# A change to a kernel

A Trainium2 kernel in raw Bass. Each change is traced through the code before it is run; then its result is given, and at the end why.

## The inputs

From the reference program:

~~~python
D_MODEL = 1024
BATCH = 1
SEQ = 1024
DEPTH = 1
N_MIXERS = 2
N_CONV_LAYERS = (DEPTH + N_MIXERS - 1) // N_MIXERS
N_ATTN_LAYERS = DEPTH // N_MIXERS
CONV_KERNEL = 31
CONV_EXPAND = 2
HEAD_DIM = 128
HEADS_PER_GROUP = D_MODEL // HEAD_DIM
DILATED_GROUPS = ((128, 1), (512, 4), (2048, 16))
N_GROUPS = len(DILATED_GROUPS)
N_TOTAL_HEADS = N_GROUPS * HEADS_PER_GROUP
GROUP_WIDTH = HEADS_PER_GROUP * HEAD_DIM
QKV_WIDTH = N_GROUPS * 3 * GROUP_WIDTH
BLOCK = 128
ALIBI_MAX = 8.0
D_FF = 2816
FFN_KERNEL = 3
EPS = 1e-6
kernel_name = "hybrid_conformer_dilated_attn_convffn"
_drawn_inputs = setup_inputs
def setup_inputs(seed: int = 0) -> dict:
    key = jax.random.key(seed)
    ks = jax.random.split(key, 24)
    f32 = jnp.float32
    nrm = lambda k, shape, scale: jax.random.normal(k, shape, f32) * scale
    D, Lc, La = D_MODEL, N_CONV_LAYERS, N_ATTN_LAYERS
    return {
        "x": jax.random.normal(ks[0], (BATCH, SEQ, D), f32),
        "norm_mix": 1.0 + nrm(ks[1], (DEPTH, D), 0.02),
        "norm_ffn": 1.0 + nrm(ks[2], (DEPTH, D), 0.02),
        "cm_w_in": nrm(ks[3], (Lc, D, CONV_EXPAND * D), D ** -0.5),
        "cm_b_in": nrm(ks[4], (Lc, CONV_EXPAND * D), 0.02),
        "cm_dw": nrm(ks[5], (Lc, CONV_KERNEL, D), CONV_KERNEL ** -0.5),
        "cm_dw_b": nrm(ks[6], (Lc, D), 0.02),
        "cm_ln_g": 1.0 + nrm(ks[7], (Lc, D), 0.02),
        "cm_ln_b": nrm(ks[8], (Lc, D), 0.02),
        "cm_w_out": nrm(ks[9], (Lc, D, D), D ** -0.5),
        "cm_b_out": nrm(ks[10], (Lc, D), 0.02),
        "at_w_qkv": nrm(ks[11], (La, D, QKV_WIDTH), D ** -0.5),
        "at_q_norm": 1.0 + nrm(ks[12], (La, N_TOTAL_HEADS, HEAD_DIM), 0.02),
        "at_k_norm": 1.0 + nrm(ks[13], (La, N_TOTAL_HEADS, HEAD_DIM), 0.02),
        "at_w_out": nrm(ks[14], (La, GROUP_WIDTH, D), GROUP_WIDTH ** -0.5),
        "ff_w_up": nrm(ks[15], (DEPTH, D, 2 * D_FF), D ** -0.5),
        "ff_dw": nrm(ks[16], (DEPTH, FFN_KERNEL, 2 * D_FF), FFN_KERNEL ** -0.5),
        "ff_dw_b": nrm(ks[17], (DEPTH, 2 * D_FF), 0.02),
        "ff_w_down": nrm(ks[18], (DEPTH, D_FF, D), D_FF ** -0.5),
    }
def setup_inputs(seed=0):
    import zlib
    import numpy as np
    out = dict(_drawn_inputs(seed))
    spreads = {}
    factors = {'norm_mix': 4.163,
     'norm_ffn': 4.129,
     'cm_b_in': 4.276,
     'cm_ln_g': 4.179,
     'cm_ln_b': 5.058,
     'cm_b_out': 3.004,
     'ff_dw_b': 4.381,
     'cm_dw_b': 5.21}
    for name, (base, spread) in spreads.items():
        noise = np.random.default_rng([zlib.crc32(name.encode()), seed]).standard_normal(out[name].shape)
        drawn = base * np.exp(spread * noise) if base else spread * noise
        out[name] = __import__('jax').numpy.asarray(drawn.astype(out[name].dtype))
    for name, factor in factors.items():
        out[name] = (out[name] * factor).astype(out[name].dtype)
    return out
~~~

## The kernel

This version passes the check below. Parts that the changes do not touch are left out, as marked.

~~~python
from contextlib import ExitStack
import concourse.bass as bass
from concourse import mybir
F32 = mybir.dt.float32
F32R = mybir.dt.float32r
ALU = mybir.AluOpType
ACT = mybir.ActivationFunctionType
P = 128
EPS = 1e-6
HI, LO = 0, 1
def conformer_ffn(nc, x, norm_mix, norm_ffn, w_in, b_in, dw, dw_b, ln_g, ln_b, w_out, b_out,
                  w_up, ff_dw, ff_dw_b, w_down, out):
    SEQ, D = x.shape
    KT = D // P
    HALF = 512
    NH = SEQ // HALF
    TH = HALF // P
    NT = SEQ // P
    TAPS = dw.shape[0]
    PAD = TAPS - 1
    FFK = ff_dw.shape[0]
    FF = w_down.shape[0]
    NP = FF // P
# ... lines 24 to 33 stand in the diff
    w_in_v = w_in.rearrange("(k p) n -> p k n", p=P)
    w_out_v = w_out.rearrange("(k p) n -> p k n", p=P)
    w_up_v = w_up.rearrange("(k p) n -> p k n", p=P)
    w_down_v = w_down.rearrange("(k p) n -> p k n", p=P)
    ctx = ExitStack()
    with ctx:
        def sb(name, shape, dt=F32):
            return ctx.enter_context(nc.sbuf_tensor(name, shape, dt))
        def sem(name):
            return ctx.enter_context(nc.semaphore(name))
        ITEM = KT * 2 * P
        W = PAD + HALF
        work_at = nc.sbuf_base + -nc.sbuf_base % 32
        work = sb("work", [P, 14336])
        hT = sb("hT", [P, NH, 2, KT, HALF], F32R)
        u_all = sb("u_all", [P, NH * KT * W])
        raw = sb("raw", [P, 2, ITEM])
        wsp = sb("wsp", [P, 2, 2, ITEM], F32R)
        cols = sb("cols", [P, 480])
# ... lines 53 to 59 stand in the diff
            size = 4
            for n in shape[1:]:
                size *= n
            assert byte + size <= 14336 * 4
            return nc.alloc_sbuf_tensor_at(name, shape, dt, offset=work_at + byte)
# ... lines 65 to 84 stand in the diff
            return raw[:, n % 2, :].rearrange("p (k g c) -> p k g c", k=KT, g=2)
        def wtile(slot, part, k, g):
            o = (k * 2 + g) * P
            return wsp[:, slot, part, o:o + P]
        C_DW, C_FF = 0, TAPS * KT
        C_NMIX = C_FF + (FFK + 1) * 2 * NP
        C_NFFN, C_BIN, C_DWB, C_LNG, C_LNB = (C_NMIX + KT * n for n in (1, 2, 4, 5, 6))
        NCOLS = C_LNB + KT
        assert NCOLS == 480
        def col(n):
            return cols[:, n:n + 1]
        ssq, rms, rrms, eps = small[:, 0:NT], small[:, 8:16], small[:, 16:24], small[:, 24:25]
        ps = ctx.enter_context(nc.psum_tensor("ps", [P, 8, HALF], F32))
        B_G, B_A, B_CONV, B_T, B_DOWN = 0, 2, 4, 4, 4
        B_MEAN, B_VAR = (6, 3), (7, 2)
        B_UPG, B_UPV, B_LOOP = 0, 1, 2
# ... lines 101 to 108 left out
        raw_hi, raw_lo = sem("raw_hi"), sem("raw_lo")
        squared, rms_ready, rrms_ready, diag_ready = (
            sem("squared"), sem("rms_ready"), sem("rrms_ready"), sem("diag_ready"))
        turned, h_hi, h_lo = sem("turned"), sem("h_hi"), sem("h_lo")
        g_done, a_done, sig_done, glu_done = sem("g_done"), sem("a_done"), sem("sig_done"), sem("glu_done")
        tap_done = [sem("tap_done0"), sem("tap_done1")]
        conv_joined, prod_ready, pool_tap = sem("conv_joined"), sem("prod_ready"), sem("pool_tap")
        mean_done, centred, sq_done, var_added, std_done, rstd_done, scaled = (
            sem("mean_done"), sem("centred"), sem("sq_done"), sem("var_added"), sem("std_done"),
            sem("rstd_done"), sem("scaled"))
        z_hi, z_full, z_lo = sem("z_hi"), sem("z_full"), sem("z_lo")
        out_read, out_done, x2_done = sem("out_read"), sem("out_done"), sem("x2_done")
        upg_done, upv_done, down_done, added = sem("upg_done"), sem("upv_done"), sem("down_done"), sem("added")
        g_first, g_second, g_taps, v_first, v_second, v_taps = (
# ... lines 123 to 131 stand in the diff
        F1 = last0 + 5
        I_FFN = (F0, F1)
        I_END = F1 + 2 + 3 * (NQ - 1)
        def item_ready(eng, n):
            eng.wait_ge(raw_loaded[n % 2], (n // 2 + 1) * 32)
        unit_at, taps_at, n_joined = {}, [0, 0], 0
        for units in CHAINS:
            if len(units) == 2:
                for i in range(2):
                    taps_at[i] += TAPS
                    unit_at[units[i]] = (tap_done[i], taps_at[i])
            else:
                taps_at = [taps_at[0] + (TAPS + 1) // 2, taps_at[1] + TAPS // 2]
                n_joined += 1
# ... lines 146 to 156 stand in the diff
            def load_pair(par, w, c, gap):
                for g in range(2):
                    sp.dma_start(raw_pair(par)[:, :, g, :], w[:, :, bass.ds(c + g * gap, P)]).then_inc(
                        raw_loaded[par % 2], 16)
            def load_in(par, c):
                sp.dma_start(raw_pair(par)[:, :, 0, :], w_in_v[:, :, bass.ds(c * P + D, P)]).then_inc(raw_loaded[par % 2], 16)
                sp.dma_start(raw_pair(par)[:, :, 1, :], w_in_v[:, :, bass.ds(c * P, P)]).then_inc(raw_loaded[par % 2], 16)
# ... lines 164 to 173 left out
            def raw_free(n):
                sp.wait_ge(raw_lo, n - 1)
            for t in range(TH):
                sp.dma_start(x_in[:, t, :], x_v[t]).then_inc(x_loaded[t], 16)
            load_in(0, 0)
            for t in range(TH, NT):
                sp.dma_start(x_in[:, t, :], x_v[t]).then_inc(x_loaded[t], 16)
            load_in(1, 1)
            with sp.Fori(0, (KT - 2) // 2) as i:
# ... lines 183 to 188 stand in the diff
                             b_out[:, c * 512:(c + 1) * 512]).then_inc(raw_loaded[I_BOUT % 2], 16)
# ... lines 190 to 198 stand in the diff
                    raw_free(F + p)
                    load_pair(F + p, w_up_v, p * P, FF)
                if h == 1:
                    sp.wait_ge(added, NQ * TH)
                    for t in range(TH):
                        sp.dma_start(out_v[t], x2[0][:, t, :]).then_inc(stored, 16)
# ... lines 205 to 231 left out
        def _(pool):
# ... lines 233 to 239 left out
            nc.gpsimd.memset(u[0][:, :, 0:PAD], 0.0).then_inc(pad_ready, 1)
            def split_lo(n, lo, src, hi):
                pool.wait_ge(raw_hi, n + 1)
                nc.gpsimd.tensor_tensor(lo, src, hi.bitcast(F32), ALU.subtract).then_inc(raw_lo, 1)
            def split_slot(n, par, slot):
# ... lines 245 to 296 stand in the diff
        @block.scalar
        def _(a):
# ... lines 299 to 315 left out
            def split_hi(n, dst, src=None):
                item_ready(a, n)
                src = raw[:, n % 2, :] if src is None else src
                nc.scalar.activation(dst, src, ACT.Copy).then_inc(raw_hi, 1)
            def square(n_before, t, src, junk, waits):
                for w, value in waits:
                    a.wait_ge(w, value)
                if n_before:
                    a.wait_ge(squared, n_before)
                nc.scalar.activation(junk, src, ACT.Square, accum_out=ssq[:, t:t + 1]).then_inc(squared, 1)
# ... lines 326 to 329 left out
            def turned_hi(stage, slot, gain):
                for k in range(KT):
                    n = stage * KT + k
                    a.wait_ge(turned, n + 1)
                    nc.scalar.activation(hT[:, slot, HI, k, :], ps[:, B_T + n % 4, :], ACT.Copy,
                                         scale=col(gain + k)).then_inc(h_hi, 1)
# ... lines 336 to 340 left out
            split_hi(0, wsp[:, 0, HI, :])
            a.wait_ge(cols_ready, 1)
            turned_hi(0, 0, C_NMIX)
# ... lines 344 to 349 stand in the diff
                    a.wait_ge(g_done, c * NH + h + 1)
                    if c:
                        a.wait_ge(glu_done, (c - 1) * NH + 1 + h)
                    nc.scalar.activation(sig[:, h, :], ps[:, B_G + h, :], ACT.Sigmoid,
                                         bias=col(C_BIN + KT + c)).then_inc(sig_done, 1)
            product_at = [0]
            def products(count):
                for i in range(product_at[0], product_at[0] + count):
                    n, j = divmod(i, TAPS)
                    c, h = POOL_UNITS[n]
                    if j == 0:
                        a.wait_ge(glu_done, NH * c + h + 1)
                    if j >= RING:
                        a.wait_ge(pool_tap, n * (TAPS - 1) + max(j - RING, 1))
                    elif n:
                        a.wait_ge(pool_tap, n * (TAPS - 1))
                    src, w = u[h][:, c, j:j + HALF], col(C_DW + j * KT + c)
                    if j == 0:
                        ins = nc.scalar.activation(ring[:, 0, :], src, ACT.Identity, scale=w, bias=col(C_DWB + c))
                    else:
# ... lines 370 to 399 stand in the diff
                                         bias=col(C_LNB + k)).then_inc(signal, 1)
# ... lines 401 to 431 stand in the diff
                                                        (1, B_UPV, upv_done, y_v, v_first, act_lo)):
                    a.wait_ge(done, n + 1)
# ... lines 434 to 456 left out
            def group(h, q, s, i=0, work=(), last=False):
                n = I_FFN[h] + 2 + 3 * s
                pair(h, q * 2, 0, (s + 1) % 2, down_next=item(n + 2, i))
                if work:
                    work[0]()
                pair(h, q * 2 + 1, 1, (s + 1) % 2, other_next=item(n + 3, i),
                     own_next=None if last else item(n + 4, i))
                if work:
                    work[1]()
            def first_pairs(h):
                pair(h, 0, 0, 0)
# ... lines 468 to 485 stand in the diff
            first_pairs(1)
            with a.Fori(0, (NQ - 3) // 2) as i:
# ... lines 488 to 492 left out
        def _(dve):
            v = nc.vector
            def diagonals(stage, h, waits):
                dve.wait_ge(rms_ready, stage + 1)
                v.reciprocal(rrms[:, h * TH:(h + 1) * TH], rms[:, h * TH:(h + 1) * TH]).then_inc(rrms_ready, 1)
                for w, value in waits:
# ... lines 499 to 505 stand in the diff
                for k in range(KT):
                    n = stage * KT + k
                    dve.wait_ge(h_hi, n + 1)
# ... lines 509 to 525 stand in the diff
                units = CHAINS[n]
                if len(units) == 2:
                    chains = [(unit, range(TAPS)) for unit in units]
                else:
                    chains = [(units[0], range(0, TAPS, 2)), (units[0], range(1, TAPS, 2))]
                for step in range(len(chains[0][1])):
                    for i, ((c, h), taps) in enumerate(chains):
                        if step >= len(taps):
                            continue
                        j = taps[step]
# ... lines 536 to 542 stand in the diff
                        src, w = u[h][:, c, j:j + HALF], col(C_DW + j * KT + c)
                        if j == 0:
                            ins = v.tensor_scalar(acc, src, w, col(C_DWB + c), ALU.mult, ALU.add)
# ... lines 546 to 556 stand in the diff
                        taps_done[i] += 1
                    for work in (hooks or {}).get(step, ()):
# ... lines 559 to 567 stand in the diff
                for c in conv_order[h]:
                    v.tensor_tensor(u[h][:, c, PAD:], u[h][:, c, PAD:], ps[:, B_MEAN[h], :],
# ... lines 570 to 583 stand in the diff
                dve.wait_ge(out_done, h * DH * TH + i + 1)
                dve.wait_ge(x_again[h], 16)
                x2_t = x2[h][:, t, d * 512:(d + 1) * 512]
                v.tensor_tensor(x2_t, x2_t, ps[:, t, :], ALU.add).then_inc(x2_done, 1)
            dve.wait_ge(cols_turned, 1)
            v.tensor_copy(cols[:, :], ps[:, 0, 0:NCOLS]).then_inc(cols_ready, 1)
            dve.wait_ge(ident_ready, 1)
            diagonals(0, 0, [(cols_ready, 1)])
            turned_lo(0, 0, C_NMIX)
            diagonals(1, 1, [(turned, KT)])
# ... lines 594 to 615 stand in the diff
                w1 = cols[:, bass.ds(f + (C_FF + 2 * NP), 1)]
                w0 = cols[:, bass.ds(f + C_FF, 1)]
                dve.wait_ge(first, n + 1)
                def tap(dst, src, w):
                    return v.scalar_tensor_tensor(out=dst, in0=src, scalar=w, in1=dst, op0=ALU.mult, op1=ALU.add)
# ... lines 621 to 650 left out
            def group(h, q, s, conv_taps=lambda n: None, between=lambda: None):
                pair(h, q * 2, 0, (s + 1) % 2, conv_taps=conv_taps)
                between()
                pair(h, q * 2 + 1, 1, (s + 1) % 2, down_of=q + (h * NQ - 1), conv_taps=conv_taps)
            ffn_input(0)
            pair(0, 0, 0, 0)
            pair(0, 1, 1, 0)
            with dve.Fori(0, NI) as i:
# ... lines 659 to 675 stand in the diff
            centre(1)
            group(0, NQ - 2, 2 * NI, between=lambda: scale(1))
# ... lines 678 to 692 left out
        def _(pe):
            mm = nc.tensor.matmul
            PASSES = ((HI, HI), (HI, LO), (LO, HI))
            def turn(stage, src):
                pe.wait_ge(diag_ready, stage + 1)
                for k in range(KT):
                    n = stage * KT + k
                    if n >= 4:
# ... lines 701 to 707 stand in the diff
                    if each is not None:
                        pe.wait_ge(h_lo, each + k + 1)
                    for n, (pw, px) in enumerate(PASSES):
# ... lines 711 to 722 stand in the diff
            for r, k in enumerate((P, TAPS * KT - P, 4 * NP, 4 * NP, 7 * KT)):
                ins = nc.tensor.transpose(ps[:, 0, at:at + k], rows[0:k, r, :], ident[0:k, 0:k])
                at += k
# ... lines 726 to 741 stand in the diff
                    pe.wait_ge(s, value)
                    ins = mm(ps[:, B_MEAN[h], :], ones[:, :], u[h][:, c, PAD:], start=(n == 0), stop=(n == KT - 1))
                ins.then_inc(mean_done, 1)
# ... lines 745 to 751 stand in the diff
                    d, kh = divmod(i, 2)
                    pe.wait_ge(raw_lo, n + 1)
# ... lines 754 to 765 stand in the diff
                        if kh:
                            for part in (HI, LO):
                                ins = mm(ps[:, t, :], one_row[:, :], b_row[:, part, d * 512:(d + 1) * 512],
# ... lines 769 to 775 stand in the diff
                    if t >= t_free:
                        pe.wait_ge(added, n * TH + (t - 1))
                    for b in range(DH):
# ... lines 779 to 783 left out
                    ins.then_inc(down_done, 1)
            def in_wd(part, o):
                return wd[:, part, o:o + 512]
            def up_pair(n, item_, slot):
# ... lines 788 to 794 stand in the diff
                pe.wait_ge(raw_lo, item_ + 3)
                down(q + (h * NQ - 1), s % 2, in_wd)
            def first_pairs(h):
# ... lines 798 to 805 stand in the diff
                for s in range(2):
                    group(0, i * 2 + (s + 1), i * 6 + (F0 + 2 + 3 * s), s)
# ... lines 808 to 840 left out
~~~

## The check

Each version is built for the chip and then run in the instruction-level simulator with its race detector on. The run must end, and the outputs must be finite and agree with the reference within bounds. A version can fail by a data race, a semaphore race, a deadlock, NaN or inf, wrong values, a read of memory that it has not written, or a refusal by the build. The simulator fills memory that was never written with NaN and refuses most reads of bytes that still belong to an earlier tile.

## Change 1, to the kernel above

~~~diff
--- before.py
+++ after.py
@@ -24,10 +24,12 @@
     NQ = NP // 2
     DH = D // 512
     assert NH == 2 and KT == 8 and DH == 2 and FFK == 3 and NP == 22
-    CHAINS = [((0, 0), (0, 1)), ((1, 0), (1, 1)), ((3, 0), (4, 0)), ((6, 0),), ((7, 0),), ((3, 1),)]
-    POOL_UNITS = [(2, 0), (5, 0), (2, 1)]
+    CHAINS = [((0, 0),), ((2, 0),), ((3, 0), (4, 0)), ((6, 0), (7, 0)), ((0, 1), (1, 1))]
+    POOL_UNITS = [(1, 0), (5, 0), (2, 1), (3, 1)]
     LOOP_FIRST = 4
-    RING = 4
+    RING = 3
+    TAPS_BEFORE, TAPS_A_TURN = 3, 6
+    assert TAPS_BEFORE % RING == 0 and TAPS_A_TURN % RING == 0
     NI = (NQ - 3) // 2
     x_v = x.rearrange("(t p) d -> t p d", p=P)
     out_v = out.rearrange("(t p) d -> t p d", p=P)
@@ -53,7 +55,7 @@
         ident = sb("ident", [P, P])
         ones = sb("ones", [P, P])
         one_row = sb("one_row", [1, P], F32R)
-        diag_acc = sb("diag_acc", [P, HALF])
+        acc_sum = sb("acc_sum", [P, HALF])
         small = sb("small", [P, 32])
         tails = sb("tails", [P, 2 * NP * (FFK - 1)])
         def over(byte, name, shape, dt=F32):
@@ -65,20 +67,18 @@
         x_in = over(0, "x_in", [P, NT, D])
         rows = over(32768, "rows", [P, 5, P])
         sig = over(53248, "sig", [P, NH, HALF])
-        odd_sum = over(32768, "odd_sum", [P, HALF])
+        diag = over(32768, "diag", [P, HALF])
         act = over(0, "act", [P, 2, 2, 2, HALF], F32R)
         wd = over(16384, "wd", [P, 2, ITEM], F32R)
         y_g = over(32768, "y_g", [P, HALF])
         y_v = over(34816, "y_v", [P, HALF])
-        sq = over(36864, "sq", [P, 2, HALF])
-        std = over(40960, "std", [P, HALF])
-        rstd = over(43008, "rstd", [P, HALF])
         ring = over(36864, "ring", [P, RING, HALF])
+        norm = [over(at, f"norm{h}", [P, 4, HALF]) for h, at in enumerate((0, 36864))]
         b_row = over(45056, "b_row", [1, 2, D], F32R)
         u = [u_all[:, h * KT * W:(h + 1) * KT * W].rearrange("p (k s) -> p k s", k=KT) for h in range(NH)]
         x2 = [u_all[:, h * KT * W:h * KT * W + TH * D].rearrange("p (t d) -> p t d", t=TH) for h in range(NH)]
         sig_flat = sig[:, :, :].rearrange("p h s -> p (h s)")
-        sq_flat = sq[:, :, :].rearrange("p h s -> p (h s)")
+        junk = [norm[h][:, 0:2, :].rearrange("p n s -> p (n s)") for h in range(NH)]
         def banks(b):
             return ps[:, b:b + 2, :].rearrange("p b s -> p (b s)")
         def raw_pair(n):
@@ -123,9 +123,10 @@
             sem("g_first"), sem("g_second"), sem("g_taps"), sem("v_first"), sem("v_second"), sem("v_taps"))
         silu_done, prod_done, act_hi, act_lo = (
             sem("silu_done"), sem("prod_done"), sem("act_hi"), sem("act_lo"))
-        I_BOUT = KT
+        I_BOUT = 2 * KT - 1
         I_OUT = (tuple(range(I_BOUT + 1, I_BOUT + 5)), )
-        F0 = I_BOUT + 5
+        I_IN_LAST = I_BOUT + 5
+        F0 = I_IN_LAST + 1
         last0 = F0 + 2 + 3 * (NQ - 1)
         I_OUT += ((last0, last0 + 1, last0 + 3, last0 + 4), )
         I_DOWN_LAST = last0 + 2
@@ -146,11 +147,16 @@
                 unit_at[units[0]] = (conv_joined, n_joined)
         for n, unit in enumerate(POOL_UNITS):
             unit_at[unit] = (pool_tap, (TAPS - 1) * (n + 1))
+        LOOP_TAPS, LOOP_JOINED = tuple(taps_at), n_joined
         for n in range(NI):
-            unit_at[(LOOP_FIRST + n, 1)] = (tap_done[0], taps_at[0] + TAPS * (n + 1))
+            unit_at[(LOOP_FIRST + n, 1)] = (conv_joined, n_joined + n + 1)
         assert len(unit_at) == KT * NH
-        LOOP_TAPS = taps_at[0]
-        conv_order = [(0, 1, 3, 4, 2, 5, 6, 7), tuple(range(KT))]
+        conv_order = [(0, 1, 2, 3, 4, 6, 7, 5), (7, 0, 1, 2, 4, 5, 6, 3)]
+        A_UNIT = TAPS - 1
+        def tap_cut(n):
+            return min(max(5 * (n - 2), 0), 2 * TAPS - 2)
+        def out_slot(h, i):
+            return (i + 1 - h) % 2
         block = ctx.enter_context(nc.Block())
         @block.sync
         def _(sp):
@@ -183,6 +189,12 @@
                 for j in range(2):
                     raw_free(i * 2 + (2 + j))
                     load_in(j, i * 2 + (2 + j))
+            with sp.Fori(0, (KT - 2) // 2) as i:
+                for j in range(2):
+                    raw_free(i * 2 + (KT + j))
+                    load_in(j, i * 2 + j)
+            raw_free(2 * KT - 2)
+            load_in(2 * KT - 2, KT - 2)
             raw_free(I_BOUT)
             for c in range(2):
                 sp.dma_start(raw[0:1, I_BOUT % 2, c * 512:(c + 1) * 512],
@@ -190,9 +202,11 @@
             for i, n in enumerate(I_OUT[0]):
                 raw_free(n)
                 load_out(n, i)
-                if i == 1:
+                if i == 2:
                     sp.wait_ge(z_lo, KT)
                     sp.dma_start(x2[0], x_v[0:TH].rearrange("t p d -> p t d")).then_inc(x_again[0], 16)
+            raw_free(I_IN_LAST)
+            load_in(I_IN_LAST, KT - 1)
             def ffn_loads(h):
                 F = I_FFN[h]
                 for p in range(2):
@@ -245,52 +259,60 @@
                 split_lo(n, wsp[:, slot, LO, :], raw[:, par % 2, :], wsp[:, slot, HI, :])
             def split_down(n, par):
                 split_lo(n, wd[:, LO, :], raw[:, par % 2, :], wd[:, HI, :])
+            def tap(unit, j, turn=0):
+                c, h = POOL_UNITS[unit]
+                pool.wait_ge(prod_ready, turn * TAPS_A_TURN + (unit * TAPS + j + 1))
+                if unit or j > 1:
+                    pool.wait_ge(pool_tap, turn * TAPS_A_TURN + (unit * A_UNIT + j - 1))
+                before = ring[:, 0, :] if j == 1 else acc_sum[:, :]
+                dst = u[h][:, c, PAD:] if j == TAPS - 1 else acc_sum[:, :]
+                nc.gpsimd.tensor_tensor(dst, before, ring[:, j % RING, :], ALU.add).then_inc(pool_tap, 1)
             def taps(unit, first, last):
-                c, h = POOL_UNITS[unit]
                 for j in range(max(first, 1), last):
-                    pool.wait_ge(prod_ready, unit * TAPS + j + 1)
-                    done = unit * (TAPS - 1) + j - 1
-                    if done:
-                        pool.wait_ge(pool_tap, done)
-                    before = ring[:, 0, :] if j == 1 else diag_acc[:, :]
-                    dst = u[h][:, c, PAD:] if j == TAPS - 1 else diag_acc[:, :]
-                    nc.gpsimd.tensor_tensor(dst, before, ring[:, j % RING, :], ALU.add).then_inc(pool_tap, 1)
-            for n in range(4):
+                    tap(unit, j)
+            for n in range(2 * KT - 1):
                 split_slot(n, n, n % 2)
-            pool.wait_ge(turned, 2 * KT)
-            taps(0, 0, 10)
-            split_slot(4, 4, 0)
-            taps(0, 10, 22)
-            split_slot(5, 5, 1)
-            taps(0, 22, TAPS)
-            split_slot(6, 6, 0)
-            taps(1, 0, 10)
-            split_slot(7, 7, 1)
+                for i in range(tap_cut(n - 1), tap_cut(n)):
+                    if i % TAPS:
+                        tap(i // TAPS, i % TAPS)
+            taps(1, tap_cut(2 * KT - 2) - TAPS, TAPS)
             split_lo(I_BOUT, b_row[:, LO, :], raw[0:1, I_BOUT % 2, 0:D], b_row[:, HI, :])
-            taps(1, 10, TAPS)
-            for i in range(2):
-                split_slot(I_OUT[0][i], I_OUT[0][i], i)
+            split_slot(I_OUT[0][0], I_OUT[0][0], out_slot(0, 0))
+            split_slot(I_OUT[0][1], I_OUT[0][1], out_slot(0, 1))
             taps(2, 0, 6)
-            split_slot(I_OUT[0][2], I_OUT[0][2], 0)
-            taps(2, 6, 12)
-            split_slot(I_OUT[0][3], I_OUT[0][3], 1)
-            taps(2, 12, 24)
+            split_slot(I_OUT[0][2], I_OUT[0][2], out_slot(0, 2))
+            taps(2, 6, 11)
+            split_slot(I_OUT[0][3], I_OUT[0][3], out_slot(0, 3))
+            taps(2, 11, 16)
+            split_slot(I_IN_LAST, I_IN_LAST, 1)
+            taps(2, 16, 22)
             split_slot(F0, F0, 0)
-            taps(2, 24, TAPS)
+            taps(2, 22, TAPS)
+            taps(3, 0, TAPS_BEFORE)
             def ffn_splits(h):
                 F = I_FFN[h]
                 split_slot(F + 1, F + 1, 1)
-                with pool.Fori(0, (NQ - 1) // 2) as i:
+                turns = NI if h == 0 else (NQ - 1) // 2
+                with pool.Fori(0, turns) as i:
                     for s in range(2):
                         n = F + 2 + 3 * s
                         split_slot(i * 6 + n, n, 0)
                         split_slot(i * 6 + (n + 1), n + 1, 1)
                         split_down(i * 6 + (n + 2), n + 2)
+                        if h == 0:
+                            for j in range(TAPS_A_TURN // 2):
+                                tap(3, TAPS_BEFORE + s * (TAPS_A_TURN // 2) + j, i)
             ffn_splits(0)
+            for j in range(TAPS_BEFORE + NI * TAPS_A_TURN, TAPS):
+                tap(3, j)
+            for n in range(F0 + 2 + 6 * NI, last0, 3):
+                split_slot(n, n, 0)
+                split_slot(n + 1, n + 1, 1)
+                split_down(n + 2, n + 2)
             for i in range(4):
                 if i == 2:
                     split_down(I_DOWN_LAST, I_DOWN_LAST)
-                split_slot(I_OUT[1][i], I_OUT[1][i], i % 2)
+                split_slot(I_OUT[1][i], I_OUT[1][i], out_slot(1, i))
             split_slot(F1, F1, 0)
             ffn_splits(1)
             split_slot(I_END, I_END, 0)
@@ -344,6 +366,7 @@
             for t in range(TH, NT):
                 square(t, t, x_in[:, t, :], sig_flat, [(x_loaded[t], 16)])
             root(1, NT)
+            split_hi(1, wsp[:, 1, HI, :])
             turned_hi(1, 1, C_NMIX)
             def sigmoids(c):
                 for h in range(NH):
@@ -370,30 +393,54 @@
                         ins = nc.scalar.activation(ring[:, j % RING, :], src, ACT.Copy, scale=w)
                     ins.then_inc(prod_ready, 1)
                 product_at[0] += count
-            split_hi(1, wsp[:, 1, HI, :])
+            def sigmoid(n):
+                a.wait_ge(g_done, n + 1)
+                if n >= 2:
+                    a.wait_ge(glu_done, n - 1)
+                nc.scalar.activation(sig[:, n % 2, :], ps[:, B_G + n % 2, :], ACT.Sigmoid,
+                                     bias=col(C_BIN + KT + n % KT)).then_inc(sig_done, 1)
+            def product(unit, j, turn=0):
+                c, h = POOL_UNITS[unit]
+                if j == 0:
+                    a.wait_ge(glu_done, h * KT + c + 1)
+                if j >= RING:
+                    a.wait_ge(pool_tap, turn * TAPS_A_TURN + (unit * A_UNIT + max(j - RING, 1)))
+                elif unit:
+                    a.wait_ge(pool_tap, unit * A_UNIT)
+                if j == 0:
+                    ins = nc.scalar.activation(ring[:, 0, :], u[h][:, c, 0:HALF], ACT.Identity,
+                                               scale=col(C_DW + c), bias=col(C_DWB + c))
+                else:
+                    src = u_all[:, bass.ds(turn * TAPS_A_TURN + ((h * KT + c) * W + j), HALF)]
+                    w = cols[:, bass.ds(turn * (TAPS_A_TURN * KT) + (C_DW + j * KT + c), 1)]
+                    ins = nc.scalar.activation(ring[:, j % RING, :], src, ACT.Copy, scale=w)
+                ins.then_inc(prod_ready, 1)
+            product_at = [0]
+            def products(count):
+                for i in range(product_at[0], product_at[0] + count):
+                    product(i // TAPS, i % TAPS)
+                product_at[0] += count
             a.wait_ge(squared, NT)
-            for c in range(KT):
-                if c and c + 1 < KT:
-                    a.wait_ge(a_done, c * NH)
-                    split_hi(c + 1, wsp[:, (c + 1) % 2, HI, :])
-                sigmoids(c)
-                if c == KT - 2:
-                    split_hi(I_BOUT, b_row[:, HI, :], raw[0:1, I_BOUT % 2, 0:D])
-                products({2: 13, 3: 12, 4: 6, 5: 13, 6: 13, 7: 5}.get(c, 0))
-            a.wait_ge(a_done, KT * NH)
-            for i in range(2):
-                split_hi(I_OUT[0][i], wsp[:, i, HI, :])
+            for n in range(2 * KT - 2):
+                if n:
+                    a.wait_ge(a_done, n)
+                    split_hi(n + 1, wsp[:, (n + 1) % 2, HI, :])
+                sigmoid(n)
+                if tap_cut(n + 1):
+                    products(tap_cut(n + 1) + 1 - product_at[0])
+            products(2 * TAPS - product_at[0])
+            split_hi(I_BOUT, b_row[:, HI, :], raw[0:1, I_BOUT % 2, 0:D])
+            a.wait_ge(a_done, 2 * KT - 2)
+            split_hi(I_OUT[0][0], wsp[:, out_slot(0, 0), HI, :])
             def layernorm_stats(h):
                 for k in range(KT):
                     n = h * KT + k
                     a.wait_ge(centred, n + 1)
-                    if n >= 2:
+                    if k >= 2:
                         a.wait_ge(var_added, n - 1)
-                    nc.scalar.activation(sq[:, n % 2, :], u[h][:, conv_order[h][k], PAD:], ACT.Square).then_inc(sq_done, 1)
+                    nc.scalar.activation(norm[h][:, k % 2, :], u[h][:, conv_order[h][k], PAD:], ACT.Square).then_inc(sq_done, 1)
                 a.wait_ge(var_added, (h + 1) * KT)
-                if h:
-                    a.wait_ge(rstd_done, h)
-                nc.scalar.activation(std[:, :], ps[:, B_VAR[h], :], ACT.Sqrt, bias=eps).then_inc(std_done, 1)
+                nc.scalar.activation(norm[h][:, 2, :], ps[:, B_VAR[h], :], ACT.Sqrt, bias=eps).then_inc(std_done, 1)
             def silus(h, k0, k1):
                 def silu(k, dst, signal):
                     nc.scalar.activation(dst, u[h][:, k, PAD:], ACT.Silu, scale=col(C_LNG + k),
@@ -401,31 +448,38 @@
                 for k in range(k0, k1 + 1):
                     if k < k1:
                         a.wait_ge(scaled, h * KT + k + 1)
-                        silu(k, hT[:, 1, HI, k, :], z_hi)
+                        silu(k, hT[:, 0, HI, k, :], z_hi)
                     if k > k0:
                         a.wait_ge(z_hi, h * KT + k)
                         silu(k - 1, u[h][:, k - 1, PAD:], z_full)
-            a.wait_ge(pool_tap, 2 * (TAPS - 1))
             layernorm_stats(0)
-            silus(0, 0, KT)
-            a.wait_ge(rstd_done, 1)
-            products(8)
+            sigmoid(2 * KT - 2)
+            silus(0, 0, KT // 2)
+            a.wait_ge(a_done, 2 * KT - 1)
+            split_hi(I_OUT[0][1], wsp[:, out_slot(0, 1), HI, :])
+            silus(0, KT // 2, KT)
+            products(7)
             a.wait_ge(out_read, 1)
-            split_hi(I_OUT[0][2], wsp[:, 0, HI, :])
-            products(6)
+            split_hi(I_OUT[0][2], wsp[:, out_slot(0, 2), HI, :])
+            products(5)
             a.wait_ge(out_done, TH)
-            split_hi(I_OUT[0][3], wsp[:, 1, HI, :])
-            products(12)
+            split_hi(I_OUT[0][3], wsp[:, out_slot(0, 3), HI, :])
+            products(5)
             a.wait_ge(out_read, 2)
-            split_hi(F0, wsp[:, 0, HI, :])
-            products(TAPS - 26)
+            split_hi(I_IN_LAST, wsp[:, 1, HI, :])
             def ffn_input(h):
                 for t in range(TH):
-                    square(NT + h * TH + t, h * TH + t, x2[h][:, t, :], sq_flat,
-                           [(x2_done, (h * DH + 1) * TH + t + 1), (pool_tap, 3 * (TAPS - 1)), (var_added, (h + 1) * KT)])
+                    square(NT + h * TH + t, h * TH + t, x2[h][:, t, :], junk[h], [(x2_done, (h * DH + 1) * TH + t + 1)])
                 root(h, NT + (h + 1) * TH)
+                if h == 0:
+                    split_hi(I_FFN[h], wsp[:, 0, HI, :])
+                    sigmoid(2 * KT - 1)
+                    products(5)
+                    a.wait_ge(a_done, 2 * KT)
                 split_hi(I_FFN[h] + 1, wsp[:, 1, HI, :])
-                turned_hi(2 + h, 0, C_NFFN)
+                turned_hi(2 + h, 1, C_NFFN)
+                if h == 0:
+                    products(3 * TAPS + TAPS_BEFORE - product_at[0])
             def pair(h, p, par, slot, down_next=None, other_next=None, own_next=None):
                 n = p + h * NP
                 for g, bank, done, dst, first, free in ((0, B_UPG, upg_done, y_g, g_first, prod_done),
@@ -468,18 +522,23 @@
                 pair(h, 1, 1, 0, other_next=item(I_FFN[h] + 2), own_next=item(I_FFN[h] + 3))
             ffn_input(0)
             first_pairs(0)
+            def tap_products(s, i):
+                for j in range(TAPS_A_TURN // 2):
+                    product(3, TAPS_BEFORE + s * (TAPS_A_TURN // 2) + j, i)
             with a.Fori(0, NI) as i:
                 for s in range(2):
-                    group(0, i * 2 + (s + 1), s, i)
+                    group(0, i * 2 + (s + 1), s, i, (lambda: None, lambda: tap_products(s, i)))
+            for j in range(TAPS_BEFORE + NI * TAPS_A_TURN, TAPS):
+                product(3, j)
             layernorm_stats(1)
             group(0, NQ - 2, 2 * NI, 0, (lambda: silus(1, 0, 4), lambda: silus(1, 4, KT)))
             group(0, NQ - 1, 2 * NI + 1)
             a.wait_ge(down_done, (NQ - 1) * TH)
             split_hi(I_DOWN_LAST, wd[:, HI, :])
             a.wait_ge(out_read, 3)
-            split_hi(I_OUT[1][2], wsp[:, 0, HI, :])
+            split_hi(I_OUT[1][2], wsp[:, out_slot(1, 2), HI, :])
             a.wait_ge(out_done, 3 * TH)
-            split_hi(I_OUT[1][3], wsp[:, 1, HI, :])
+            split_hi(I_OUT[1][3], wsp[:, out_slot(1, 3), HI, :])
             a.wait_ge(out_read, 4)
             split_hi(F1, wsp[:, 0, HI, :])
             ffn_input(1)
@@ -499,7 +558,7 @@
                     dve.wait_ge(w, value)
                 dve.wait_ge(rrms_ready, stage + 1)
                 for t in range(TH):
-                    ins = v.tensor_scalar(diag_acc[:, t * P:(t + 1) * P], ident[:, :],
+                    ins = v.tensor_scalar(diag[:, t * P:(t + 1) * P], ident[:, :],
                                           rrms[:, h * TH + t:h * TH + t + 1], None, ALU.mult)
                 ins.then_inc(diag_ready, 1)
             def turned_lo(stage, slot, gain):
@@ -509,17 +568,17 @@
                     v.scalar_tensor_tensor(out=hT[:, slot, LO, k, :], in0=ps[:, B_T + n % 4, :], scalar=col(gain + k),
                                            in1=hT[:, slot, HI, k, :].bitcast(F32), op0=ALU.mult,
                                            op1=ALU.subtract).then_inc(h_lo, 1)
-            def glu(c):
-                for h in range(NH):
-                    dve.wait_ge(sig_done, c * NH + h + 1)
-                    dve.wait_ge(a_done, c * NH + h + 1)
-                    spots = [(u[h][:, c, PAD:], 0)]
-                    if h == 0:
-                        spots.insert(0, (u[1][:, c, 0:PAD], HALF - PAD))
-                    for dst, s in spots:
-                        ins = v.scalar_tensor_tensor(out=dst, in0=ps[:, B_A + h, s:], scalar=col(C_BIN + c),
-                                                     in1=sig[:, h, s:], op0=ALU.add, op1=ALU.mult)
-                    ins.then_inc(glu_done, 1)
+            def glu(n):
+                h, c = divmod(n, KT)
+                dve.wait_ge(sig_done, n + 1)
+                dve.wait_ge(a_done, n + 1)
+                spots = [(u[h][:, c, PAD:], 0)]
+                if h == 0:
+                    spots.insert(0, (u[1][:, c, 0:PAD], HALF - PAD))
+                for dst, s in spots:
+                    ins = v.scalar_tensor_tensor(out=dst, in0=ps[:, B_A + n % 2, s:], scalar=col(C_BIN + c),
+                                                 in1=sig[:, n % 2, s:], op0=ALU.add, op1=ALU.mult)
+                ins.then_inc(glu_done, 1)
             taps_done = [0, 0]
             joined = [0]
             def conv(n, hooks=None):
@@ -536,7 +595,7 @@
                         if taps_done[i]:
                             dve.wait_ge(tap_done[i], taps_done[i])
                         if step == 0:
-                            dve.wait_ge(glu_done, c * NH + h + 1)
+                            dve.wait_ge(glu_done, h * KT + c + 1)
                         if step == 0 and joined[0]:
                             dve.wait_ge(conv_joined, joined[0])
                         acc = ps[:, B_CONV + i, :]
@@ -546,11 +605,9 @@
                         elif step == 0:
                             ins = v.tensor_scalar(acc, src, w, None, ALU.mult)
                         else:
-                            dst = acc
-                            if len(units) == 2 and j == TAPS - 1:
-                                dst = src
-                            elif len(units) == 1 and j == TAPS - 2:
-                                dst = odd_sum[:, :]
+                            dst = src if j == TAPS - 1 else acc
+                            if j == TAPS - 1 and len(units) == 1:
+                                dve.wait_ge(tap_done[1], taps_done[1])
                             ins = v.scalar_tensor_tensor(out=dst, in0=src, scalar=w, in1=acc,
                                                          op0=ALU.mult, op1=ALU.add)
                         ins.then_inc(tap_done[i], 1)
@@ -559,9 +616,9 @@
                         work()
                 if len(units) == 1:
                     c, h = units[0]
-                    for i in range(2):
-                        dve.wait_ge(tap_done[i], taps_done[i])
-                    v.tensor_tensor(u[h][:, c, PAD:], ps[:, B_CONV, :], odd_sum[:, :], ALU.add).then_inc(conv_joined, 1)
+                    dve.wait_ge(tap_done[0], taps_done[0])
+                    v.tensor_tensor(u[h][:, c, PAD:], u[h][:, c, PAD:], ps[:, B_CONV + 1, :],
+                                    ALU.add).then_inc(conv_joined, 1)
                     joined[0] += 1
             def centre(h):
                 dve.wait_ge(mean_done, h + 1)
@@ -570,14 +627,14 @@
                                     ALU.subtract).then_inc(centred, 1)
             def scale(h):
                 dve.wait_ge(std_done, h + 1)
-                v.reciprocal(rstd[:, :], std[:, :]).then_inc(rstd_done, 1)
+                v.reciprocal(norm[h][:, 3, :], norm[h][:, 2, :]).then_inc(rstd_done, 1)
                 dve.wait_ge(rstd_done, h + 1)
                 for k in range(KT):
-                    v.tensor_tensor(u[h][:, k, PAD:], u[h][:, k, PAD:], rstd[:, :], ALU.mult).then_inc(scaled, 1)
+                    v.tensor_tensor(u[h][:, k, PAD:], u[h][:, k, PAD:], norm[h][:, 3, :], ALU.mult).then_inc(scaled, 1)
             def z_low(h, k0, k1):
                 for k in range(k0, k1):
                     dve.wait_ge(z_full, h * KT + k + 1)
-                    v.tensor_tensor(hT[:, 1, LO, k, :], u[h][:, k, PAD:], hT[:, 1, HI, k, :].bitcast(F32),
+                    v.tensor_tensor(hT[:, 0, LO, k, :], u[h][:, k, PAD:], hT[:, 0, HI, k, :].bitcast(F32),
                                     ALU.subtract).then_inc(z_lo, 1)
             def add_out(h, i):
                 d, t = divmod(i, TH)
@@ -594,22 +651,26 @@
             turned_lo(1, 1, C_NMIX)
             glu(0)
             dve.wait_ge(pad_ready, 1)
-            conv(0, {15: [lambda: glu(1)]})
-            glu(2)
-            conv(1, {14: [lambda: glu(3)], 29: [lambda: glu(4)]})
-            conv(2, {13: [lambda: glu(5)], 27: [lambda: glu(6)]})
-            conv(3)
-            glu(7)
-            conv(4)
+            def at(first, every, works):
+                return {first + every * i: [w] for i, w in enumerate(works)}
+            def glus(a, b):
+                return [lambda n=n: glu(n) for n in range(a, b)]
+            conv(0, at(7, 8, glus(1, 3)))
+            conv(1, at(6, 8, glus(3, 5)))
+            conv(2, at(6, 8, glus(5, 9)))
+            conv(3, at(5, 8, glus(9, 13)))
+            glu(2 * KT - 3)
             centre(0)
             scale(0)
+            glu(2 * KT - 2)
             z_low(0, 0, KT)
-            conv(5, {14: [lambda: add_out(0, 0)]})
-            for n in range(1, DH * TH):
-                add_out(0, n)
+            adds = [lambda n=n: add_out(0, n) for n in range(DH * TH)]
+            conv(4, {**at(8, 2, adds[:TH]), **at(23, 2, adds[TH:])})
             def ffn_input(h):
-                diagonals(2 + h, h, [(pool_tap, (TAPS - 1) * len(POOL_UNITS)), (turned, (2 + h) * KT)])
-                turned_lo(2 + h, 0, C_NFFN)
+                diagonals(2 + h, h, [(turned, (2 + h) * KT)])
+                if h == 0:
+                    glu(2 * KT - 1)
+                turned_lo(2 + h, 1, C_NFFN)
             def later_taps(h, p, g, bank, y, first, second, done):
                 n = p + h * NP
                 f = p + g * NP
@@ -659,17 +720,28 @@
                 next_tap = [0]
                 def conv_taps(count):
                     for j in range(next_tap[0], min(next_tap[0] + count, TAPS)):
-                        dve.wait_ge(tap_done[0], i * TAPS + (LOOP_TAPS + j))
-                        acc = ps[:, B_LOOP, :]
+                        e = j % 2
+                        per_turn = (TAPS + 1 - e) // 2
+                        dve.wait_ge(tap_done[e], i * per_turn + (LOOP_TAPS[e] + j // 2))
+                        if j < 2:
+                            dve.wait_ge(conv_joined, i + LOOP_JOINED)
+                        acc = ps[:, B_LOOP + e, :]
                         src = u_all[:, bass.ds(i * W + ((KT + LOOP_FIRST) * W + j), HALF)]
                         w = cols[:, bass.ds(i + (C_DW + j * KT + LOOP_FIRST), 1)]
                         if j == 0:
                             ins = v.tensor_scalar(acc, src, w, cols[:, bass.ds(i + (C_DWB + LOOP_FIRST), 1)],
                                                   ALU.mult, ALU.add)
+                        elif j == 1:
+                            ins = v.tensor_scalar(acc, src, w, None, ALU.mult)
                         else:
+                            if j == TAPS - 1:
+                                dve.wait_ge(tap_done[1], i * (TAPS // 2) + (LOOP_TAPS[1] + TAPS // 2))
                             ins = v.scalar_tensor_tensor(out=src if j == TAPS - 1 else acc, in0=src, scalar=w,
                                                          in1=acc, op0=ALU.mult, op1=ALU.add)
-                        ins.then_inc(tap_done[0], 1)
+                        ins.then_inc(tap_done[e], 1)
+                        if j == TAPS - 1:
+                            dve.wait_ge(tap_done[0], i * per_turn + (LOOP_TAPS[0] + per_turn))
+                            v.tensor_tensor(src, src, ps[:, B_LOOP + 1, :], ALU.add).then_inc(conv_joined, 1)
                     next_tap[0] += count
                 for s in range(2):
                     group(0, i * 2 + (s + 1), s, conv_taps)
@@ -701,7 +773,7 @@
                         pe.wait_ge(h_lo, n - 3)
                     for t in range(TH):
                         ins = mm(ps[:, B_T + n % 4, t * P:(t + 1) * P], src[:, t, k * P:(k + 1) * P],
-                                 diag_acc[:, t * P:(t + 1) * P], start=True, stop=True)
+                                 diag[:, t * P:(t + 1) * P], start=True, stop=True)
                     ins.then_inc(turned, 1)
             def project(bank, slot, g, x_slot, signal, each=None):
                 for k in range(KT):
@@ -711,12 +783,14 @@
                         ins = mm(ps[:, bank, :], wtile(slot, pw, k, g), hT[:, x_slot, px, k, :],
                                  start=(k == 0 and n == 0), stop=(k == KT - 1 and n == 2))
                 ins.then_inc(signal, 1)
-            def in_pair(c, slot):
-                pe.wait_ge(raw_lo, c + 1)
-                for bank, g, free, signal in ((B_G, 0, sig_done, g_done), (B_A, 1, glu_done, a_done)):
-                    for h in range(NH):
-                        pe.wait_ge(free, (c - 1) * NH + h + 1)
-                        project(bank + h, slot, g, h, signal)
+            def in_pair(n, par, h, item_=None, after=None):
+                pe.wait_ge(raw_lo, (n if item_ is None else item_) + 1)
+                for i, (bank, g, free, signal) in enumerate(((B_G, 0, sig_done, g_done), (B_A, 1, glu_done, a_done))):
+                    if after is None:
+                        pe.wait_ge(free, n - 1)
+                    else:
+                        pe.wait_ge(*after[i])
+                    project(bank + par, par, g, h, signal)
             pe.wait_ge(ident_ready, 1)
             pe.wait_ge(rows_loaded, 11 * 16)
             at = 0
@@ -726,16 +800,18 @@
             assert at == NCOLS
             ins.then_inc(cols_turned, 1)
             pe.wait_ge(ones_ready, 3)
-            for h in range(NH):
-                turn(h, x_in[:, h * TH:(h + 1) * TH, :])
+            for n in range(2):
+                turn(n, x_in[:, n * TH:(n + 1) * TH, :])
                 pe.wait_ge(cols_ready, 1)
-                pe.wait_ge(raw_lo, 1)
-                project(B_G + h, 0, 0, h, g_done, each=h * KT)
-                project(B_A + h, 0, 1, h, a_done)
-            with pe.Fori(1, KT - 1, 2) as c:
-                in_pair(c, 1)
-                in_pair(c + 1, 0)
-            in_pair(KT - 1, 1)
+                pe.wait_ge(raw_lo, n + 1)
+                project(B_G + n, n, 0, 0, g_done, each=n * KT)
+                project(B_A + n, n, 1, 0, a_done)
+            with pe.Fori(2, KT, 2) as n:
+                in_pair(n, 0, 0)
+                in_pair(n + 1, 1, 0)
+            with pe.Fori(KT, 2 * KT - 2, 2) as n:
+                in_pair(n, 0, 1)
+                in_pair(n + 1, 1, 1)
             def statistics(h):
                 for n, c in enumerate(conv_order[h]):
                     s, value = unit_at[(c, h)]
@@ -745,7 +821,7 @@
                 for k in range(KT):
                     n = h * KT + k
                     pe.wait_ge(sq_done, n + 1)
-                    mm(ps[:, B_VAR[h], :], ones[:, :], sq[:, n % 2, :], start=(k == 0),
+                    mm(ps[:, B_VAR[h], :], ones[:, :], norm[h][:, k % 2, :], start=(k == 0),
                        stop=(k == KT - 1)).then_inc(var_added, 1)
             def project_out(h):
                 for i, n in enumerate(I_OUT[h]):
@@ -754,12 +830,14 @@
                     for t in range(TH):
                         if d and not kh:
                             pe.wait_ge(x2_done, h * DH * TH + t + 1)
+                        elif h == 0 and not kh:
+                            pe.wait_ge((sig_done, glu_done)[t // 2], 2 * KT - 1 - t % 2)
                         if t == 0 and d == 0:
                             pe.wait_ge(z_lo, h * KT + (kh + 1) * KT // 2)
                         for k in range(KT // 2):
                             for m, (pz, pw) in enumerate(PASSES):
-                                ins = mm(ps[:, t, :], hT[:, 1, pz, kh * KT // 2 + k, t * P:(t + 1) * P],
-                                         wsp[:, i % 2, pw, k * 512:(k + 1) * 512],
+                                ins = mm(ps[:, t, :], hT[:, 0, pz, kh * KT // 2 + k, t * P:(t + 1) * P],
+                                         wsp[:, out_slot(h, i), pw, k * 512:(k + 1) * 512],
                                          start=(not kh and k == 0 and m == 0), stop=False)
                         if t == TH - 1 and not kh:
                             ins.then_inc(out_read, 1)
@@ -769,7 +847,9 @@
                                          start=False, stop=(part == LO))
                             ins.then_inc(out_done, 1)
             statistics(0)
+            in_pair(2 * KT - 2, 0, 1)
             project_out(0)
+            in_pair(2 * KT - 1, 1, 1, I_IN_LAST, ((x2_done, DH * TH - 2), (x2_done, DH * TH)))
             def down(n, slot, weights, t_free=2):
                 pe.wait_ge(act_lo, n * 2 + 2)
                 for t in range(TH):
@@ -788,7 +868,7 @@
                 pe.wait_ge(raw_lo, item_ + 1)
                 for bank, g, free, signal in ((B_UPG, 0, g_taps, upg_done), (B_UPV, 1, v_taps, upv_done)):
                     pe.wait_ge(free, n)
-                    project(bank, slot, g, 0, signal)
+                    project(bank, slot, g, 1, signal)
             def group(h, q, item_, s):
                 up_pair(q * 2 + h * NP, item_, 0)
                 up_pair(q * 2 + (h * NP + 1), item_ + 1, 1)
@@ -798,8 +878,8 @@
                 turn(2 + h, x2[h])
                 pe.wait_ge(x2_done, (h + 1) * DH * TH)
                 pe.wait_ge(raw_lo, I_FFN[h] + 1)
-                project(B_UPG, 0, 0, 0, upg_done, each=(2 + h) * KT)
-                project(B_UPV, 0, 1, 0, upv_done)
+                project(B_UPG, 0, 0, 1, upg_done, each=(2 + h) * KT)
+                project(B_UPV, 0, 1, 1, upv_done)
                 up_pair(h * NP + 1, I_FFN[h] + 1, 1)
             first_pairs(0)
             with pe.Fori(0, NI) as i:
~~~

### Trace

1. Hunks in order.
- CHAINS, POOL_UNITS, RING 4→3, TAPS_BEFORE=3 and TAPS_A_TURN=6 are set.
- `diag_acc` splits into `acc_sum` (own SBUF) and `diag` (work byte 32768). `sq`, `std` and `rstd` give way to `norm[0]` (byte 0) and `norm[1]` (36864), and `odd_sum` is dropped.
- Items are renumbered, with I_BOUT=15, I_OUT 16..19, I_IN_LAST=20 and F0=21.
- `unit_at`, `conv_order`, `tap_cut` and `out_slot` change.
- SP loads each w_in pair twice.
- Pool interleaves taps with splits, and unit 3 spans the FFN loop.
- ACT gets `sigmoid(n)` and `product(unit, j, turn)`.
- DVE gets `glu(n)`, a new join and a two-chain loop on banks 2 and 3.
- PE handles one half per `in_pair`. z moves to hT slot 0 and FFN input to slot 1.

2. Work bytes.
- x_in is 0..32768; norm[0] 0..8192; act 0..16384; wd 16384..32768.
- diag and y_g are both 32768..34816; rows 32768..35328; y_v ends at 36864.
- ring is 36864..43008; norm[1] 36864..45056; b_row 45056..53248; sig ends at 57344 = 14336*4. It fits.

Who still holds an overlapped area?
- diag over rows: DVE waits `cols_ready`, which follows `cols_turned`, PE's last read of rows.
- norm[0] over x_in: ACT writes it after `centred`, long after `turned` 16.
- norm[1] over ring: the first Square waits `centred` 9, so mean(1), so `pool_tap` 120 for (3,1). All ring reads are over.
- diag stage 3 over y_g: `rms_ready` 4 comes after ACT's last FFN pair, and in that pair ACT waited `prod_done`, which DVE's last read of y_g raises.
- Diag stage 2 is read by turn(2), before `upg_done` lets y_g be written.

3. Items. SP's loops give 2..7, then 8..13; then 14 (c=6), 15, 16..19, 20 (c=7), 21. ACT's hi order is 0, 1, 2..14 (`split_hi(n + 1)` for n=1..13), 15, 16, 17, 18, 19, 20, 21, 22. Pool's lo order is the same, so counts on `raw_hi` and `raw_lo` name the right item. Each item brings 32 on its parity, as `item_ready` expects.

4. Weight slots: can a split overwrite weights in use?
- 16 goes to slot 1 after `a_done` 14 (in_pair 13 read slot 1).
- 17 goes to slot 0 after `a_done` 15.
- 18 goes to slot 1 after `out_read` 1, 19 to slot 0 after `out_done` 4, 20 to slot 1 after `out_read` 2.
- 21 goes to slot 0 after the squares waited x2_done 8; 22 goes to slot 1 after `a_done` 16.

Every reuse is covered.

5. PSUM around the postponed pairs.
- in_pair(14) writes banks 0 and 2 after sig_done and glu_done 13, whose readers were n=12.
- project_out(0) waits by t: sig_done 15 (bank 0), sig_done 14 (bank 1), glu_done 15 (bank 2), glu_done 14 (bank 3). These are exactly the last readers.
- in_pair(15) writes bank 1 after x2_done 6 (d=1, t=1) and bank 3 after x2_done 8.
- Does project(B_UPV) on bank 1 collide with sigmoid(15)? PE has no direct wait on sig_done 16. However, `each=(2 + h) * KT` makes it wait for h_lo 17, and DVE issues `glu(2 * KT - 1)`, which waits sig_done 16, before `turned_lo`. Ordered.
- turn(2) writes banks 4..7. conv(4) used 4 and 5, its last taps sit before `diagonals` on DVE, and the Trainium skill's page on PSUM calls that queue strict FIFO. PE waits `diag_ready`.

6. hT. z goes to slot 0, whose readers were in_pair 0..7. FFN goes to slot 1, read by in_pair 8..15, and `a.wait_ge(a_done, 2 * KT)` precedes turned_hi(2, 1). LO follows through h_hi. For h=1, ACT has already passed the `upg_done` of the last h=0 pair.

7. Conv join. In a single unit, step 15 writes j=30 into src. Odd taps also read src, but `dve.wait_ge(tap_done[1], taps_done[1])` closes that. The join then waits tap_done[0] and adds bank 5; only one tensor input is in PSUM. The next conv waits conv_joined before reusing bank 5. Single conv has 16 steps, so hooks 7, 15 and 6, 14 fire; pairs have 31 steps, so hooks 30 and 29 exist. glu 0..15 each run once, in order.

8. Loop chain. taps_at runs (16,15), (32,30), then +31 three times: (125,123). n_joined=2.
- i=0, j=0 waits tap_done[0]≥125; j=1 waits tap_done[1]≥123; j=30 waits 140 and odd 138; the join waits 141 and makes conv_joined 3.
- i=3 (channel 7): starts 173 and 168, join 189, conv_joined 6 = `n_joined + n + 1`.

mean(1) on bank 3 takes channel 7 first and waits 6, so the loop's use of bank 3 is finished. u channel 7 was written by glu(15), and the loop's later tap_done waits order it.

9. Products and ring of 3. product j overwrites the slot of tap j-3. j=3 (slot 0) waits tap 1, which reads slot 0; j=4 waits tap 1; j=5 waits tap 2. A new unit waits unit*30. In the loop, turn i with j=3 waits 90+6i+1, one stricter than needed. Pool has already reached 90+6i+2, so it is met. Because 6%3==0, slot numbers hold across turns; source +6i and column +48i name tap j+6i. After NI=4, taps 27..30 remain, and j=30 writes u.

10. Deadlock between ACT and Pool? At ACT step n products reach index tap_cut(n+1); Pool's taps after split n+1 reach one below that, and split_hi(n+1) precedes the products. At n=8, product 31 waits 30 taps. Tap 30 runs after split 9, which ACT has issued. The loop ends at 61 products, then 62; Pool finishes taps 29 and 30.

Unit 2:
- ACT 7 products against Pool taps 1..5.
- Item 18, products to j=11 against taps to 10.
- Item 19, j to 16 against taps to 15.
- Item 20, then taps 16..21, while ACT issues j 17..21 after sigmoid(15).

sigmoid(15) needs in_pair(15), hence raw_lo 21, already given before those taps. The final 12 products reach unit 3 j=2, matching `taps(3, 0, TAPS_BEFORE)`. No cycle.

11. FFN loop. Pool group s splits n, n+1, n+2, then three taps. ACT gives hi for n+2..n+4 in group s, then three products. n+4's load needs item n+2 split, which Pool does before its taps. The leftover groups 47 and 50 end at last0=53; taps 27..30 come first, and their products come before layernorm_stats(1). h=1 makes five turns.

12. x2[0] reload waits z_lo 8; it covers u[0] only, while unit 2 and conv(4) read u[1]. add_out hooks in conv(4) need z_lo, already produced by `z_low(0, 0, KT)`. `sigmoid(2 * KT - 2)` is issued before the silus, so `glu(14)` gets sig_done 15.

13. Left-out lines cannot be seen for stale names such as `sq_flat`, so nothing is claimed from them. Every traced place closes. The riskiest access is in_pair(15) and the FFN's reuse of bank 1, closed by `after` on x2_done and by h_lo behind glu(15); next is norm[1] over ring, closed by the pool_tap wait of mean(1). The forecast is that the version passes.

Verdict before the run: it passes the check (chance of passing: 85 in 100).

### Result

The version passed the check.

## Why change 1 passed

A near version failed with a data race:

~~~text
PsumBankConflict: PSUM bank conflict (core 0): DVE READ(ps) and the earlier PE WRITE(ps) both use PSUM bank 3, partitions 0-31, and nothing orders them: the earlier instruction is PE instruction #2344 and engine DVE is only synchronized with PE instructions through #2341.
Prior Instruction I-5462 :  PE Matmult wait:S[pool_tap]>=90 out=[dt.float32@ps_set+1536:[[4096, 128], [1, 512]]] in=[dt.float32@u_all_set+5450:[[8672, 128], [1, 512]], dt.float32@ones_set:[[128, 128], [1, 128]]] start_tensor_calc=False stop_tensor_calc=False tile_size=(128, 128) tile_position=(0, 0) 
[cut]
~~~

From that version to this one:

~~~diff
--- before.py
+++ after.py
@@ -152,5 +152,5 @@
             unit_at[(LOOP_FIRST + n, 1)] = (conv_joined, n_joined + n + 1)
         assert len(unit_at) == KT * NH
-        conv_order = [(0, 1, 2, 3, 4, 6, 7, 5), (0, 1, 2, 4, 5, 6, 7, 3)]
+        conv_order = [(0, 1, 2, 3, 4, 6, 7, 5), (7, 0, 1, 2, 4, 5, 6, 3)]
         A_UNIT = TAPS - 1
         def tap_cut(n):
~~~

The delicate place is PSUM bank 3. `B_MEAN[1]` is 3, and the change makes the FFN loop accumulate its odd taps in `ps[:, B_LOOP + e, :]`, with `B_LOOP` 2, so also bank 3. The line that keeps them apart is `(7, 0, 1, 2, 4, 5, 6, 3)` in `conv_order`. Channel 7 of half 1 is the loop's last, and its `unit_at` value is `conv_joined` 6. DVE raises that on the join that reads bank 3 last, so PE's first mean product waits for every loop use of the bank.

The near version began 0, 1, 2. Channels 0 and 1 wait on `tap_done` values that `conv(4)` has reached, and channel 2 on `pool_tap` 90, all met without the loop's joins. The message shows that third product: `pool_tap]>=90`, with u_all offset 5450 = 8·542 + 2·542 + 30. It writes `ps_set+1536`, which is bank 3, and a DVE read there is unordered with it. That read is likely a loop tap or join; the printed part does not name it.

The rule is in the message, and the Trainium skill's PSUM page agrees: two engines on one bank and quadrant need an order, whatever they access.

On a chip. No chip run of this version is shown, and a pass in the simulator leaves that open.

The trace in hindsight. The forecast was right. Step 8 decides it: it recounts `taps_at` to (125,123), the last join to 189 and 6, and says mean(1) "takes channel 7 first and waits 6", which is the order the near version lacked. Step 13 ranked in_pair(15) and norm[1] as riskier and did not name bank 3 there, although the reason was on the page. Two are loose. Step 9's "one stricter than needed" holds only for turns after the first: at i=0 the wait is exact, since tap 1 reads slot 0. Step 6 names only `upg_done` for h=1, although the product into `B_UPV` reads the same hT slot after it; ACT's wait on `upv_done` in the same pair is what closes that. The result settles, for the simulator, step 13's doubt about stale names in left-out lines. The place of `statistics(1)` in PE's stream is also left out, and step 8 did not need it, since the semaphore orders the bank wherever it stands.

To carry over. When a loop on one engine takes a second PSUM bank that another engine later accumulates in, check that the first write there waits for the loop's last use, not merely that some later write of the group does.
